# A change to a kernel

A Trainium2 kernel in raw Bass. Each change is traced through the code before it is run; then its result is given, and at the end why.

## The inputs

From the reference program:

~~~python
D_MODEL = 1024
BATCH = 1
SEQ = 1024
DEPTH = 2
SSM_HEADS = 16
SSM_HEAD_DIM = 64
SSM_INNER = SSM_HEADS * SSM_HEAD_DIM
SSM_GROUPS = 2
SSM_STATE = 128
SSM_CONV = 5
SSM_CHUNK = 128
SSM_XBC = SSM_INNER + 2 * SSM_GROUPS * SSM_STATE
POOL_WIDTH = D_MODEL
POOL_WINDOWS = (2, 4, 8, 16)
POOL_GROUP = POOL_WIDTH // len(POOL_WINDOWS)
EVEN_IN = SSM_INNER + SSM_XBC + 2 * SSM_HEADS + POOL_WIDTH
EVEN_MIX = SSM_INNER + POOL_WIDTH
ATT_HEADS = 8
ATT_HEAD_DIM = 64
ATT_BLOCK = 128
REL_BUCKETS = 32
REL_MAX_DIST = 128
FF = 2816
FF_CONV = 3
EPS = 1e-6
N_EVEN = (DEPTH + 1) // 2
N_ODD = DEPTH // 2
kernel_name = 'hybrid_ssd_pool_diffattn_encoder'
~~~

The reference program's inputs, by name, type and shape:

~~~text
x: float32 [1, 1024, 1024]
c: float32 [1, 1024]
norm_g: float32 [2, 4, 1024]
w_ada: float32 [2, 1024, 6144]
b_ada: float32 [2, 6144]
e_w_in: float32 [1, 1024, 3616]
e_conv_w: float32 [1, 5, 1536]
e_conv_b: float32 [1, 1536]
e_dt_bias: float32 [1, 2, 16]
e_a_log: float32 [1, 2, 16]
e_d_skip: float32 [1, 16]
e_ssm_norm: float32 [1, 1024]
e_pool_w: float32 [1, 4, 256, 256]
e_pool_scale: float32 [1, 1024]
e_w_out: float32 [1, 2048, 1024]
o_w_qkv: float32 [1, 1024, 3072]
o_lam_q1: float32 [1, 64]
o_lam_k1: float32 [1, 64]
o_lam_q2: float32 [1, 64]
o_lam_k2: float32 [1, 64]
o_subln: float32 [1, 128]
o_w_o: float32 [1, 1024, 1024]
rel_table: float32 [32, 8]
f_w_up: float32 [2, 1024, 5632]
f_conv_w: float32 [2, 3, 2816]
f_conv_b: float32 [2, 2816]
f_w_down: float32 [2, 2816, 1024]
~~~

## The kernel

This version passes the check below. Parts that the changes do not touch are left out, as marked.

~~~python
from contextlib import ExitStack
import numpy as np
import concourse.bass as bass
from concourse import mybir
P = 128
SEQ = 1024
D = 1024
KT = D // P
CH = SEQ // P
HALF = 512
SSM_HEADS, SSM_HEAD_DIM, SSM_GROUPS, SSM_STATE = 16, 64, 2, 128
HPG = SSM_HEADS // SSM_GROUPS
SSM_XBC = 1024 + 2 * SSM_GROUPS * SSM_STATE
POOL_WINDOWS = (2, 4, 8, 16)
ATT_HEADS, ATT_DH = 8, 64
# ... lines 16 to 25 left out
P_BADA, P_C, P_SSMN, P_PSC, P_SUBLN = 0, 96, 104, 112, 120
P_NG, P_CW = 0, 64
P_FCW, P_FCB, P_CB = 0, 66, 110
U_DT, U_U, U_XS, U_Z = 0, 1, 9, 21
U_OUTB, U_OUTA = 29, 37
# ... lines 31 to 35 left out
def build(nc, io, out):
    ctx = ExitStack()
    with ctx:
        base = (nc.sbuf_base + 31) // 32 * 32
        KB = 1024
        def at(name, kb, shape, dt=F32):
            return nc.alloc_sbuf_tensor_at(name, shape, dt, offset=base + int(kb * KB))
        def sem(name):
            return ctx.enter_context(nc.semaphore(name))
        X = at("x_res", 0, [P, KT, SEQ])
        Hh = at("h_hi", 32, [P, KT, SEQ], F32R)
        Hl = at("h_lo", 64, [P, KT, SEQ], F32R)
# ... lines 48 to 51 left out
        AR = 120
# ... lines 53 to 75 left out
        MS = AR + 82
        ident = at("ident", MS, [P, P])
        ones = at("ones", MS + 0.5, [P, P])
# ... lines 79 to 84 left out
        eps = at("eps", MS + 3.8125, [P, 8])
        lamv = at("lam_v", MS + 3.875, [P, 8])
        ada_r = [at("ada_part0", AR + 80.25, [P, 256]), at("ada_part1", MS + 4.25, [P, 256])]
        nlam = at("neg_lam", MS + 3.9375, [P, 8])
        NR = ADA_END - ADA_START
# ... lines 90 to 94 left out
        pG = ctx.enter_context(nc.psum_tensor("psum_gemm", [P, 2, 1024], F32))
        pM = ctx.enter_context(nc.psum_tensor("psum_misc", [P, 2, 1024], F32))
# ... lines 97 to 101 left out
        o_dram = scratch("o_scratch", [ATT_HEADS, P, SEQ])
# ... lines 103 to 197 left out
        def sums_pe(pe, tile, first=True, last=True):
            for c in range(CH):
                mm = pe.matmul(pM[:, 1, c:c + 1], tile[:, c * P:(c + 1) * P], ones[:, 0:1],
# ... lines 201 to 223 left out
        def shift_pe(pe, e, u, x):
            s = (u + x) % 2
            pe.wait_ge(s_lo, u + x + 1)
            for w in (w_hi, w_lo):
                for k in range(KT):
                    mm = pe.matmul(pG[:, 0, 2 * x:2 * x + 2], w[:, s, k * P:(k + 1) * P],
                                   bhl[:, e // 2 - 1, k], start=(w is w_hi and k == 0), stop=(w is w_lo and k == KT - 1),
                                   skip_group_check=True)
# ... lines 232 to 238 left out
        def unnormed_pe(pe, e, dst):
            n = e // 2 - 1
            pe.wait_ge(s_wf, 32 * (n + 1))
            def unit(k, x):
                for h in range(2):
                    c = slice(h * HALF, (h + 1) * HALF)
                    mm = pe.matmul(dst(x)[:, c], w_f[:, x, k * P:(k + 1) * P], Hf[:, k, c], start=(k == 0), stop=(k == KT - 1))
# ... lines 246 to 306 left out
        def norm(who, eng, e, src, a, b, between=None, after_first=None):
# ... lines 308 to 310 left out
            def lo(k, done):
# ... lines 312 to 788 left out
        def inproj_act(act):
# ... lines 790 to 792 left out
            def yp_evac(q):
# ... lines 794 to 798 left out
                act.activation(t[:, m, n * HALF:(n + 1) * HALF],
                               pM[:, (q % 3) // 2, (q % 3) % 2 * HALF:(q % 3) % 2 * HALF + HALF], ACT.Copy,
                               scale=par[:, 0, P_PSC + 2 * g + m:P_PSC + 2 * g + m + 1]).then_inc(s_ype, 1)
# ... lines 802 to 819 left out
            for j in range(12):
# ... lines 821 to 829 left out
                act.activation(ca[:, s], cp[:, s, 0:SEQ], ACT.Identity, bias=par[:, 2, P_CB + j:P_CB + j + 1],
                               scale=par[:, 1, P_CW + j:P_CW + j + 1]).then_inc(s_tap, 1)
                if j:
                    silu(j - 1)
            for j in range(8):
# ... lines 835 to 847 left out
                if j == 7:
                    act.wait_ge(s_cs2, 2)
                    act.activation(T2[0:32, :], pM[0:32, 0], ACT.Copy).then_inc(s_T2h, 1)
# ... lines 851 to 853 left out
        def inproj_dve(dve):
# ... lines 855 to 864 left out
            for j in range(8):
# ... lines 866 to 879 left out
                dve.scalar_tensor_tensor(pg[:, s], w[:, s, 8:8 + SEQ], 1.0 / POOL_WINDOWS[g],
                                         up[:, s, 8:8 + SEQ], ALU.mult, ALU.subtract).then_inc(s_pg, 1)
# ... lines 882 to 894 left out
            for j in range(8):
                if j == 7:
                    bias_dve(dve)
                if j == 7:
# ... lines 899 to 901 left out
                    dve.tensor_tensor(T2[32:64, :], pM[0:32, 0], T2[0:32, :].bitcast(F32), ALU.subtract).then_inc(s_T2l, 1)
# ... lines 903 to 953 left out
        s_oh, s_ol = sem("split_hi_done"), sem("split_lo_done")
        s_evb, s_accs = sem("outb_then_c11"), sem("acc_saved")
        def mods_pe(pe):
            pe.wait_ge(s_mods, 2)
            for m in range(2):
                mm = pe.transpose(pM[:, 1, m * NR:(m + 1) * NR], ada_r[1][0:NR, m * P:(m + 1) * P], ident[0:NR, 0:NR])
            mm.then_inc(s_red, 1)
# ... lines 961 to 971 left out
        def shift_splits(dve, ns, done):
# ... lines 973 to 978 left out
            for n in ns:
                dve.tensor_tensor(bhl[:, n, :, 1], shift(n), bhl[:, n, :, 0].bitcast(F32), ALU.subtract).then_inc(s_small, 1)
        NL = ADA_ALL - ADA_END
# ... lines 982 to 994 left out
        def late_turn_pe(pe):
            pe.wait_ge(s_mods, 5)
            for m in range(2):
                mm = pe.transpose(pG[:, 0, 768 + m * NL:768 + (m + 1) * NL], ada_rl[0:NL, m * P:(m + 1) * P],
                                  ident[0:NL, 0:NL])
            mm.then_inc(s_red, 1)
# ... lines 1001 to 1068 left out
        def ssd_loads(pool):
            pool.wait_ge(s_silu, 12)
            pool.dma_start(dtT[:], dt_dram).then_inc(s_sdl, 16)
            pool.dma_start(dskip[:], io["e_d_skip"].to_broadcast([P, 16])).then_inc(s_sdl, 16)
            pool.dma_start(dtb[:], io["e_dt_bias"].rearrange("a b c -> a (b c)").to_broadcast([P, 32])).then_inc(s_sdl, 16)
            pool.dma_start(alog[:], io["e_a_log"].rearrange("a b c -> a (b c)").to_broadcast([P, 32])).then_inc(s_sdl, 16)
        def ssd_consts(pool):
# ... lines 1076 to 1097 left out
            pool.tensor_copy(identR[:], ident[:]).then_inc(s_sc, 1)
# ... lines 1099 to 1114 left out
        def cumsum_pe(pe):
# ... lines 1116 to 1121 left out
            pe.matmul(pM[:, 0, 512:768], ones[:], aS[:], start=True, stop=True).then_inc(s_cs2, 1)
# ... lines 1123 to 1139 left out
        def xs_copy(act, c):
# ... lines 1141 to 1143 left out
            act.activation(xS[:, c], pM[:, 0], ACT.Copy).then_inc(s_xsc[c % 2], 1)
        def softplus_act(act):
            act.wait_ge(s_sp, 2)
            act.activation(sp_[:, 2], sp_[:, 1], ACT.Exp, scale=-1.0).then_inc(s_spe, 1)
# ... lines 1148 to 1154 left out
        def scores_act(act, g):
            act.wait_ge(s_bt, g + 2)
            act.activation(Gm[:, g], pM[:, 1 - g], ACT.Copy).then_inc(s_gm, 1)
# ... lines 1158 to 1188 left out
        def cumsum_dve(dve):
# ... lines 1190 to 1198 left out
            dve.tensor_tensor(arg[:, 0, :, b], totS[:, :, b], csS[:, :, b], ALU.subtract).then_inc(s_csc, 1)
            dve.tensor_tensor(arg[:, 1, :, f], totS[:, :, f], csS[:, :, f], ALU.subtract).then_inc(s_csc, 1)
# ... lines 1201 to 1261 left out
        def diag_act(act):
# ... lines 1263 to 1265 left out
            for h in range(SSM_HEADS):
                if h == 1:
                    scores_act(act, 1)
                for d in range(2):
# ... lines 1270 to 1272 left out
                    for c in range(CH):
                        last = act.activation(E_[:, h % 2, d, c * P:(c + 1) * P], pG[:, d, c * P:(c + 1) * P], ACT.Exp,
                                              bias=csb[:, c, 16 * d + h:16 * d + h + 1])
# ... lines 1276 to 1314 left out
        def off_pe(pe):
            def outb_half(j, part):
# ... lines 1317 to 1323 left out
                kw = (lambda k: pe.wait_ge(s_ol, k + 1)) if j == 0 else None
                mm = gemm_tile(pe, u, outb_ps(j), rh=Hh, rl=Hl, ks=range(4 * part, 4 * part + 4), k_wait=kw)
                if part == 1:
                    mm.then_inc(s_used, 1)
# ... lines 1328 to 1352 left out
        def off_act(act):
            for k in range(KT):
# ... lines 1355 to 1358 left out
                act.activation(Hh[:, k], yp_in[:, k], ACT.Copy).then_inc(s_oh, 1)
            for j in range(8):
# ... lines 1361 to 1364 left out
                act.activation(acc_o[:], outb_ps(j), ACT.Copy).then_inc(s_evb, 1)
# ... lines 1366 to 1398 left out
        def off_dve(dve):
            def yp_lo(k):
                dve.wait_ge(s_oh, k + 1)
                dve.tensor_tensor(Hl[:, k], yp_in[:, k], Hh[:, k].bitcast(F32), ALU.subtract).then_inc(s_ol, 1)
# ... lines 1403 to 1433 left out
        def outa_pe(pe):
# ... lines 1435 to 1445 left out
            def unit(j, ks):
                mm = gemm_tile(pe, U_OUTA + j, outa_ps(j), rh=Hh, rl=Hl, ks=ks)
                if ks[-1] == KT - 1:
                    mm.then_inc(s_used, 1)
# ... lines 1450 to 1454 left out
            for step in range(KT + OUTA_LAG):
# ... lines 1456 to 1462 left out
                if step == KT - 1:
# ... lines 1464 to 1474 left out
        def outa_act(act):
            act.wait_ge(s_used, U_OUTA)
            for k in range(KT):
                act.wait_ge(s_yz, k + 1)
                act.activation(Hh[:, k], O[:, k], ACT.Copy, scale=ssm_norm(k)).then_inc(s_nh, 1)
                act.activation(zT[:, k] if k else sq_sum[:], O[:, k], ACT.Square).then_inc(s_sq, 1)
# ... lines 1481 to 1486 left out
            act.activation(row_f[:], pM[:, 1], ACT.Copy).then_inc(s_rowc, 1)
# ... lines 1488 to 1493 left out
        def outa_dve(dve):
# ... lines 1495 to 1501 left out
            def lo(k):
                dve.wait_ge(s_nh, KT + k + 1)
                dve.scalar_tensor_tensor(Hl[:, k], O[:, k], ssm_norm(k), Hh[:, k].bitcast(F32), ALU.mult, ALU.subtract
# ... lines 1505 to 1512 left out
            for k in range(KT):
                lo(k)
# ... lines 1515 to 1540 left out
        PIECES = ([(x, q) for q in range(6) for x in (0, 1)] + [(u, q) for u in range(2, 8) for q in range(6)]
# ... lines 1542 to 1546 left out
        def unit_end(u):
            return RING_UP + max(m for m, piece in enumerate(PIECES) if piece[0] == u)
# ... lines 1549 to 1566 left out
        T1h, T1l, T2h, T2l = (at(n, 8 * i, [P, 4, HALF], F32R) for i, n in enumerate(("t1_hi", "t1_lo", "t2_hi", "t2_lo")))
# ... lines 1568 to 1573 left out
        res_x = [at(f"res_{16 + n}", o, [P, 2, HALF], F32R) for n, o in enumerate((AR + 28, AR + 32, 108, 116, 104, 112))]
# ... lines 1575 to 1609 left out
        def ring_hi(act, L, idx):
# ... lines 1611 to 1622 left out
            act.activation(Ah[:, idx % 7, 0:src.shape[1]], src, ACT.Copy).then_inc(s_wh, 1)
        def ring_lo(dve, L, idx):
# ... lines 1625 to 1627 left out
            dve.tensor_tensor(Al[:, idx % 7, 0:n], src, Ah[:, idx % 7, 0:n].bitcast(F32), ALU.subtract).then_inc(s_wl, 1)
        def resident(k):
# ... lines 1630 to 1632 left out
            return Hh[:, kt, c], Hl[:, kt, c]
        def res_free(act, L, r):
# ... lines 1635 to 1637 left out
            elif 4 <= k < 16:
                ge(act, s_pp, RING * L + 7 * (PAIRS - 1) + (1, 5, 7)[k // 4 - 1])
            elif 16 <= k < 18:
                ge(act, s_mul, 22 * (L + 1))
            elif k >= 20:
                ge(act, s_cb, 5 * PAIRS * (L + 1))
        def res_hi(act, L, r):
            res_free(act, L, r)
            ge(act, s_rl[r % 4], 16 * (11 * L + r // 4 + 1))
            act.activation(resident(r % 22)[0], res_raw[:, r % 4], ACT.Copy).then_inc(s_rh, 1)
        def res_lo(eng, L, r):
            h, l = resident(r % 22)
            ge(eng, s_rh, 44 * L + r + 1)
            eng.tensor_tensor(l, res_raw[:, r % 4], h.bitcast(F32), ALU.subtract).then_inc(res_lo_done(L, r)[0], 1)
# ... lines 1652 to 1654 left out
        def x_turn(pe, n):
# ... lines 1656 to 1661 left out
            for c in range(CH):
                last = pe.transpose(pG[:, n % 2, c * P:(c + 1) * P], X[:, n, c * P:(c + 1) * P], ident[:])
            last.then_inc(s_xT, 1)
        def x_copy(act, n):
            ge(act, s_xT, KT + n + 1)
            act.activation(x_t[:, n], pG[:, n % 2].rearrange("p (c q) -> p c q", c=CH), ACT.Copy).then_inc(s_xC, 1)
        def gate_row_pe(pe):
            ge(pe, s_xC, 2 * KT)
            for k in range(KT):
                last = pe.matmul(pG[:, 0, k * P:(k + 1) * P], coef[:, 7, k:k + 1].to_broadcast([P, P]), ident[:],
# ... lines 1672 to 1675 left out
        def ffn_pe(pe, L, u0):
            def up(t):
# ... lines 1678 to 1680 left out
                gemm_tile(pe, uu, pG[:, 0], rh=Hh, rl=Hl).then_inc(s_used, 1)
                ge(pe, s_lo, uu + 2)
                ge(pe, s_vev, 3 * L + t - 1)
                gemm_tile(pe, uu + 1, pG[:, 1], rh=Hh, rl=Hl).then_inc(s_used, 1)
            def product(idx, bank, right, ks, start, stop):
                slot = idx % 7
                ge(pe, s_wl, RING * L + idx + 1)
                for n, k in enumerate(ks):
                    bh, bl = right(k)
                    for w, b in ((Ah, bh), (Ah, bl), (Al, bh)):
                        mm = pe.matmul(bank, w[:, slot, n * P:(n + 1) * P], b, start=(start and n == 0 and w is Ah and b is bh),
                                       stop=(stop and n == len(ks) - 1 and w is Al), skip_group_check=True)
                mm.then_inc(s_pp, 1)
            def pair(p):
# ... lines 1695 to 1702 left out
                product(x, BANKS["a"], lambda k: (Hh[:, k, LO_], Hl[:, k, LO_]), ks, True, True)
# ... lines 1704 to 1717 left out
                product(x + 4, BANKS["a"], lambda k: (Hh[:, 4 + k, LO_], Hl[:, 4 + k, LO_]), ks, False, True)
# ... lines 1719 to 1722 left out
                product(x + 6, BANKS["c"], lambda k: (Hh[:, 4 + k, HI_], Hl[:, 4 + k, HI_]), ks, False, True)
            ge(pe, s_lo, u0 + 4)
            ready = normed(pe, 3 + 4 * L)
            for step in range(KT + LAG):
                for x in range(2):
                    k = step - LAG * x
# ... lines 1729 to 1734 left out
                    mm = gemm_tile(pe, u0 + 2 + x, pG[:, x], rh=Hh, rl=Hl, ks=(k,))
                    if k == KT - 1:
                        mm.then_inc(s_used, 1)
# ... lines 1738 to 1741 left out
            for m, (u, q) in enumerate(PIECES):
                n, ks = u // 8, range(4 * q, 4 * q + piece_k(q))
                first = m == 0 or all(v != u for v, _ in PIECES[:m])
                if first and u >= 3:
# ... lines 1746 to 1749 left out
                product(RING_UP + m, down_bank(u), resident, ks, first, RING_UP + m == unit_end(u))
# ... lines 1751 to 1768 left out
        def ffn_first_act(act, L, u0):
            ge(act, s_init, 10 + 4 * L)
            ge(act, s_pair, KT * (2 * L + 1))
            act.activation(gp[:, 1:1 + SEQ], pG[:, 0], ACT.Copy).then_inc(s_gev, 1)
            act.activation(v_raw[:], pG[:, 1], ACT.Copy).then_inc(s_raw, 1)
        def ffn_act(act, L, u0):
            b = mod_of(L, 3)
            def gate(t):
# ... lines 1777 to 1779 left out
                act.activation(gate_in(t)[:, 1:1 + SEQ], pG[:, 0], ACT.Copy).then_inc(s_gev, 1)
            def value(t):
# ... lines 1782 to 1784 left out
                act.activation(val[:], pG[:, 1], ACT.Copy).then_inc(s_vev, 1)
# ... lines 1786 to 1795 left out
            act.activation(T1h[:], O[:, 0:4, HI_], ACT.Copy).then_inc(s_th, 1)
# ... lines 1797 to 1800 left out
            for k in range(4):
                act.activation(T2h[:, k], O[:, 4 + k, HI_], ACT.Identity, bias=b(4 + k)).then_inc(s_th, 1)
# ... lines 1803 to 1807 left out
            for k in range(4):
                act.activation(T3h[:, k], O[:, k, LO_], ACT.Identity, bias=dbias[:, k:k + 1]).then_inc(s_th, 1)
# ... lines 1810 to 1813 left out
            act.activation(T4h, O[:, 4:8, LO_], ACT.Copy).then_inc(s_th, 1)
# ... lines 1815 to 1817 left out
            for x in range(RING):
                p, i = divmod(x, 7)
                g = PAIRS * L + p
                if x < RING_UP and i == 0:
# ... lines 1822 to 1824 left out
                    act.activation(s1_t[:], BANKS["a"], ACT.Copy).then_inc(s_s1, 1)
                if x < RING_UP and i == 4:
                    ge(act, s_pp, RING * L + x + 1)
                    act.activation(gp[:, 1:1 + HALF], BANKS["a"], ACT.Copy).then_inc(s_c11, 1)
# ... lines 1829 to 1840 left out
                if L and s == 47:
                    ge(act, s_R, 9)
                    ge(act, s_as, 16 * 44)
                    act.activation(g_row[:], pG[:, 0], ACT.Copy).then_inc(s_raw, 1)
# ... lines 1845 to 1847 left out
                for k in range(KT):
# ... lines 1849 to 1851 left out
                    if L:
                        act.activation(pG[:, 0], O[:, k], ACT.Square, accum_out=ss[:, k:k + 1]).then_inc(s_sq, 1)
                        ge(act, s_sq, KT * 8 + k + 1)
                        act.activation(std[:, k:k + 1], ss[:, k:k + 1], ACT.Sqrt, bias=eps[:, 0:1], scale=1.0 / D
                                       ).then_inc(s_std, 1)
                    else:
                        if k >= 3:
                            ge(act, s_addV, add_v[4] + k - 2)
                        act.activation(sq[:, k % 2] if k else sq_sum[:], O[:, k], ACT.Square).then_inc(s_sq, 1)
# ... lines 1861 to 1866 left out
        def ffn_dve(dve, L, u0):
# ... lines 1868 to 1888 left out
            def first():
# ... lines 1890 to 1908 left out
            def t_sum(n, out, other):
                if n:
                    ge(dve, s_tr, 4 * L + 1 + n)
                dve.tensor_tensor(out, out, other, ALU.subtract).then_inc(s_tr, 1)
            def step(p, n, out, bank, add):
                g = 5 * (PAIRS * L + p)
                ge(dve, s_cb, g + n)
                dve.tensor_tensor(out, bank, add[:], ALU.add).then_inc(s_cb, 1)
            def second_half(p):
                ge(dve, s_pp, RING * L + 7 * p + 7)
                ge(dve, s_c11, PAIRS * L + p + 1)
                step(p, 4, gp[:, 1 + HALF:1 + SEQ], BANKS["c"], u2_t)
                ge(dve, s_cb, 5 * (PAIRS * L + p) + 5)
                conv(p + STD)
            first()
# ... lines 1924 to 1927 left out
            dve.tensor_tensor(dbias[:], mods[:, L * 48 + 28:L * 48 + 32], mods[:, L * 48 + 24:L * 48 + 28], ALU.subtract
# ... lines 1929 to 1940 left out
            dve.tensor_tensor(O[:, 0:4, LO_], O[:, 4:8, HI_], O[:, 0:4, LO_], ALU.subtract).then_inc(s_t3, 1)
# ... lines 1942 to 1945 left out
            dve.tensor_tensor(T1l[:], O[:, 0:4, HI_], T1h[:].bitcast(F32), ALU.subtract).then_inc(s_tlO, 1)
            for k in range(4):
                ge(dve, s_th, 10 * L + 2 + k)
                i = dve.scalar_tensor_tensor(T2l[:, k], O[:, 4 + k, HI_], b(4 + k), T2h[:, k].bitcast(F32), ALU.add, ALU.subtract)
# ... lines 1950 to 1952 left out
            for k in range(4):
                ge(dve, s_th, 10 * L + 6 + k)
                i = dve.scalar_tensor_tensor(T3l[:, k], O[:, k, LO_], dbias[:, k:k + 1], T3h[:, k].bitcast(F32), ALU.add,
                                             ALU.subtract)
# ... lines 1957 to 1961 left out
            dve.tensor_tensor(T4l, O[:, 4:8, LO_], T4h.bitcast(F32), ALU.subtract).then_inc(s_tlO, 1)
            for i in range(1, 7):
                ring_lo(dve, L, i)
            for x in range(RING):
                p, i = divmod(x, 7)
                if x < RING_UP:
                    if i == 1:
                        ge(dve, s_pp, RING * L + x + 1)
                        ge(dve, s_s1, PAIRS * L + p + 1)
                        step(p, 0, u2_t[:], BANKS["b"], s1_t)
                        gated(p + STD - 1)
                    if i == 3:
                        ge(dve, s_pp, RING * L + x + 1)
                        step(p, 1, u3_t[:], BANKS["e"], u2_t)
                        step(p, 2, val[:, HI_], BANKS["c"], u3_t)
                    if i == 5:
                        ge(dve, s_pp, RING * L + x + 1)
                        step(p, 3, val[:, LO_], BANKS["d"], u3_t)
# ... lines 1980 to 1997 left out
                for u in range(16):
# ... lines 1999 to 2005 left out
                    elif n and j >= 2:
# ... lines 2007 to 2009 left out
        def finish(dve, c):
# ... lines 2011 to 2018 left out
            dve.reciprocal(rs[:, c:c + 1], std[:, c:c + 1]).then_inc(s_rs, 1)
# ... lines 2020 to 2023 left out
        def ffn_pool(pool, L):
            for p in range(PAIRS):
# ... lines 2026 to 2034 left out
                pool.tensor_tensor(S12[:, 1], S12[:, 0], w[:, LO_], ALU.subtract).then_inc(s_ps, 1)
                if p:
                    ge(pool, s_wl, RING * L + 7 * p - 3)
                pool.tensor_tensor(S34[:, 0], w[:, LO_], v[:, LO_], ALU.subtract).then_inc(s_ps, 1)
                if p:
                    ge(pool, s_wl, RING * L + 7 * p)
                ge(pool, s_ps, n + 2)
                pool.tensor_tensor(S34[:, 1], w[:, HI_], S12[:, 1], ALU.subtract).then_inc(s_ps, 1)
            for r in range(1, 44, 2):
                res_lo(pool, L, r)
# ... lines 2045 to 2064 stand in the diff
        s_kqh, s_kql, s_vt = sem("kq_hi_done"), sem("kq_lo_done"), sem("v_copied")
        s_vT, s_vh, s_vl = sem("v_transposed"), sem("v_hi_done"), sem("v_lo_done")
        s_strip2 = [sem("strip_loaded0"), sem("strip_loaded1")]
# ... lines 2068 to 2082 stand in the diff
            lo, cut, hi, at_end = qkv_range(g)
            if not at_end:
                return None
            q = cut // 24 - 1
            return q // 6 + 1, q % 6 // 2, q % 2
        def bank(h, j, n):
            if h:
# ... lines 2090 to 2096 left out
        def mms_pe(pe, h, j, n, i0, i1):
# ... lines 2098 to 2100 left out
            for i in range(i0, i1):
                k, x = i // 3, i % 3
                w = (w_hi, w_hi, w_lo)[x][:, s, k * P:(k + 1) * P]
                mm = pe.matmul(ps, w, (Hh, Hl, Hh)[x][:, k, c], start=(i == 0), stop=(i == 23))
            if i1 == 24:
                mm.then_inc(s_half if n == 0 else s_used, 1)
# ... lines 2107 to 2112 left out
        def att_first_act(act):
            act.wait_ge(s_pair, 2 * KT)
            for j in range(2):
                act.activation(t_kq[j][:], pG[:, 1 - j], ACT.Copy, scale=(1.0, -ATT_DH ** -0.5)[j]).then_inc(s_raw, 1)
# ... lines 2117 to 2125 left out
        def att_pe(pe):
# ... lines 2127 to 2129 left out
            def piece(lo, hi):
                while lo < hi:
                    q, i0 = lo // 24, lo % 24
                    h, j, n = q // 6 + 1, q % 6 // 2, q % 2
                    i1 = min(24, i0 + hi - lo)
                    if i0 == 0:
                        if n == 0:
                            pe.wait_ge(s_lo, U_ATT + 3 * h + j + 1)
                        if n == 1 and j < 2 or n == 0 and j:
                            pe.wait_ge(s_kql, 4 * h + 2 * j + n)
                        elif n == 1:
                            pe.wait_ge(s_vt, 2 * h + 1)
                        elif h >= 2:
                            pe.wait_ge(s_vt, 2 * h)
                    mms(h, j, n, i0, i1)
                    lo += i1 - i0
            def scores(g):
# ... lines 2147 to 2153 left out
                for n in range(2):
                    for x, (q, k) in enumerate(((qh, kh), (ql, kh), (qh, kl))):
                        for m in range(2):
                            r = slice(64 * m, 64 * m + 64)
                            mm = pe.matmul(pM[:, m, n * HALF:(n + 1) * HALF], q[r, b * P:(b + 1) * P],
                                           k[r, n * HALF:(n + 1) * HALF], start=(x == 0), stop=(x == 2))
                            if n == 1 and x == 2:
                                mm.then_inc(s_qk, 1)
            def step(src, done, reader, value):
                if last_T[0]:
                    pe.wait_ge(*last_T[0])
                for c in range(CH):
# ... lines 2166 to 2189 stand in the diff
                ready(k)
                for n in range(2):
                    mms(0, 2, n, 3 * k, 3 * k + 3)
            scores(0)
            v_step(0)
            scores(1)
            for g in range(-1, NB):
# ... lines 2197 to 2216 stand in the diff
                c = slice(n * HALF, (n + 1) * HALF)
                act.activation(qk[h % 2][(2, 0)[j]][:, c], bank(h, j, n), ACT.Copy, scale=(1.0, -ATT_DH ** -0.5)[j]
# ... lines 2219 to 2228 stand in the diff
                split_hi(act, u)
            def probs(g):
                s8 = g % 8
                for m in range(2):
                    act.wait_ge(s_add, 2 * g + m + 1)
# ... lines 2234 to 2267 stand in the diff
            for n in range(2):
                v_copy(0, n)
            next_w(U_ATT + 4)
# ... lines 2271 to 2303 stand in the diff
            act.activation(Hh[:, k], o_raw[:, k], ACT.Copy).then_inc(s_oh, 1)
        def att_dve(dve):
            def kq_lo(h, j, n):
                c = slice(n * HALF, (n + 1) * HALF)
                i = (2, 0)[j]
                dve.wait_ge(s_kqh, 4 * h + 2 * j + n + 1)
                dve.scalar_tensor_tensor(qk[h % 2][i + 1][:, c], bank(h, j, n), (1.0, -ATT_DH ** -0.5)[j],
                                         qk[h % 2][i][:, c].bitcast(F32), ALU.mult, ALU.subtract).then_inc(s_kql, 1)
            def add_bias(g):
                h, b = g // CH, g % CH
                for m in range(2):
                    dve.wait_ge(s_qk, 2 * g + m + 1)
                    if m == 0 and b == 0:
                        dve.wait_ge(s_strip2[h % 2], 16 * (h // 2 + 1))
                    if m == 0 and g >= 3:
                        dve.wait_ge(s_aT, g - 2)
                    if m == 1 and g >= 2:
                        dve.wait_ge(s_a, g - 1)
                    t = E0[:, g % 3] if m == 0 else E1[:, g % 2]
                    dve.tensor_tensor_reduce(out=t, in0=pM[:, m],
# ... lines 2324 to 2353 stand in the diff
                                  v_hl[:, h % 2, :, 0].bitcast(F32), ALU.subtract).then_inc(s_vl, 1)
            for j in range(2):
                dve.wait_ge(s_kqh, 2 * j + 2)
                i = (2, 0)[j]
                dve.scalar_tensor_tensor(qk[0][i + 1][:], t_kq[j][:], c_in[:, j:j + 1], qk[0][i][:].bitcast(F32), ALU.add,
                                         ALU.subtract).then_inc(s_kql, 2)
            split_lo(dve, U_ATT + 4)
# ... lines 2361 to 2369 stand in the diff
                    a_lo(g)
                if e and e[1] < 2:
# ... lines 2372 to 2389 stand in the diff
        def att_pool(pool):
            def load_strip(h):
                if h >= 2:
                    pool.wait_ge(s_add, 2 * CH * (h - 1))
                pool.dma_start(strip[h % 2][:], skew_dram[h]).then_inc(s_strip2[h % 2], 16)
            pool.wait_ge(s_fs, 32)
            ge(pool, s_pp, RING)
# ... lines 2397 to 2412 stand in the diff
                    pool.dma_start(o_raw[:, 0:6], o_dram[0:6].rearrange("k p s -> p k s")).then_inc(s_ord[0], 16)
                if h == 6:
                    pool.wait_ge(s_os, 112)
                    pool.dma_start(o_raw[:, 6], o_dram[6]).then_inc(s_ord[1], 16)
        LAST = ATT_HEADS - 1
        def wo_pe(pe):
            pe.wait_ge(s_add, 2 * NB)
            def unit(j, ks):
                if ks[0] == 0:
                    pe.wait_ge(s_lo, U_WO + j + 1)
                    if j >= 2:
                        pe.wait_ge(s_eva, 8 + j - 1)
# ... lines 2425 to 2441 stand in the diff
                act.wait_ge(s_eva, 8 + j + 1)
# ... lines 2443 to 2450 stand in the diff
                if j < 7:
                    split_lo(dve, U_WO + j + 2)
                if j:
                    o_square_dve(dve, 6, j)
            split_lo(dve, U_WO + 9)
        def out_sp(sp):
# ... lines 2457 to 2523 left out
def shape_tables():
# ... lines 2525 to 2532 left out
    for g, w in enumerate(POOL_WINDOWS):
        lo, hi = np.clip(pos - w // 2, 0, SEQ), np.clip(pos - w // 2 + w, 0, SEQ)
        edge[g] = w / (hi - lo).astype(np.float32)
# ... lines 2536 to 2549 left out
~~~

## The check

Each version is built for the chip and then run in the instruction-level simulator with its race detector on. The run must end, and the outputs must be finite and agree with the reference within bounds. A version can fail by a data race, a semaphore race, a deadlock, NaN or inf, wrong values, a read of memory that it has not written, or a refusal by the build. The simulator fills memory that was never written with NaN and refuses most reads of bytes that still belong to an earlier tile.

## Change 1, to the kernel above

~~~diff
--- before.py
+++ after.py
@@ -2045,20 +2045,17 @@
         qk = [[at(f"{n}{x}_{i}", (AR, 0)[i] + 4 * j, [P, SEQ], F32R)
                for j, (n, x) in enumerate((("q_", "hi"), ("q_", "lo"), ("k_", "hi"), ("k_", "lo")))] for i in range(2)]
         strip = [at(f"bias_strip{i}", AR + 16 + 7.5 * i, [P, STRIP]) for i in range(2)]
-        o_t = at("o_head", AR + 31, [P, 2, CH, P])
+        o_f = at("o_head_T", AR + 31, [P, SEQ])
+        r_t = at("o_factor_T", AR + 35, [P, SEQ])
         v_t = at("v_T", AR + 39, [P, SEQ])
         E0 = at("probs_a", AR + 43, [P, 3, SEQ])
         E1 = at("probs_b", AR + 55, [P, 2, SEQ])
-        aT = at("att_T", AR + 63, [P, 2, 2, CH, P], F32R)
-        o_p = at("o_part", AR + 79, [P, 2, P])
-        junk = at("square_out", AR + 80, [P, P])
+        aT = at("att_T", AR + 63, [P, 2, CH, 2, P], F32R)
+        o_sq = at("o_squares", AR + 79, [P, 2 * P])
         mn = at("neg_max", AR + 80.5, [P, 8, 2])
         sums = at("prob_sums", AR + 80.5625, [P, 8, 2])
         inv = at("inv_sums", AR + 80.625, [P, 8, 2])
         ratio = at("sum_ratio", AR + 80.6875, [P, 8, 2])
-        o_ss = at("o_squares", AR + 80.75, [P, 2, 8])
-        o_sd = at("o_std", AR + 80.8125, [P, 2, 8])
-        o_rs = at("o_rstd", AR + 80.875, [P, 2, 8])
         v_hl = at("v_split", 16, [P, 2, CH, 2, P], F32R)
         o_raw = at("o_raw", 64, [P, KT, SEQ])
         s_half = sem("qkv_first_half")
@@ -2068,15 +2065,15 @@
         s_qk, s_add, s_pe, s_r, s_a = (sem("scores_done"), sem("bias_added"), sem("probs_done"), sem("ratio_steps"),
                                        sem("maps_combined"))
         s_aT, s_aTh, s_aTl, s_av = sem("att_transposed"), sem("att_T_hi_done"), sem("att_T_lo_done"), sem("av_done")
-        s_op, s_on, s_osq, s_osd, s_ors = (sem("o_part_copied"), sem("o_summed"), sem("o_squared"), sem("o_std_done"),
-                                           sem("o_rstd_done"))
-        s_of, s_oT, s_oe, s_os, s_ord = (sem("o_normed"), sem("o_transposed"), sem("o_copied"), sem("o_saved"),
-                                         [sem("o_reloaded0"), sem("o_reloaded1")])
+        s_asc, s_on, s_oms, s_osd, s_ors = (sem("map_scaled"), sem("o_squared"), sem("o_square_sums"), sem("o_std_done"),
+                                            sem("o_rstd_done"))
+        s_of, s_omc, s_os, s_ord = (sem("o_normed"), sem("o_square_sums_copied"), sem("o_saved"),
+                                    [sem("o_reloaded0"), sem("o_reloaded1")])
         NB = ATT_HEADS * CH
-        QM = 18
-        O_STD, O_STEP = 2, 4
+        NQPAIR = NB // 2
+        QPAIRS = CH // 2
         def qkv_range(g):
-            lo, hi = min(max(QM * (g + 1), 0), 144 * (ATT_HEADS - 1)), min(max(QM * (g + 2), 0), 144 * (ATT_HEADS - 1))
+            lo, hi = (min(36 * (i // 2) + 24 * (i % 2), 144 * (ATT_HEADS - 1)) for i in (g + 1, g + 2))
             cut = hi // 24 * 24
             return (lo, cut, hi, True) if cut > lo else (lo, hi, hi, False)
         def ended(g):
@@ -2166,24 +2163,26 @@
                     mm = pe.transpose(pG[:, 1, c * P:(c + 1) * P], src(c), ident[:])
                 mm.then_inc(done, 1)
                 last_T[0] = (reader, value)
-            def av(g):
-                h, i = g // CH, g % 2
-                pe.wait_ge(s_aTl, g + 1)
+            def av(p):
+                h = p // QPAIRS
+                pe.wait_ge(s_aTl, 2 * p + 2)
                 pe.wait_ge(s_vl, h + 1)
-                if g >= 1:
-                    pe.wait_ge(s_on, g)
-                o = pG[:, 0, 256 * i:256 * i + 256]
+                if p >= 1:
+                    pe.wait_ge(s_on, p)
                 for c in range(CH):
-                    pe.matmul(o, aT[:, i, 0, c], v_hl[:, h % 2, c], start=(c == 0), stop=False, skip_group_check=True)
-                    mm = pe.matmul(o[:, 0:P], aT[:, i, 1, c], v_hl[:, h % 2, c, 0], start=False, stop=(c == CH - 1),
-                                   skip_group_check=True)
+                    for x, (v, a) in enumerate(((0, 0), (0, 1), (1, 0))):
+                        mm = pe.matmul(pG[:, 0, 0:256], v_hl[:, h % 2, c, v], aT[:, a, c].rearrange("p s q -> p (s q)"),
+                                       start=(c == 0 and x == 0), stop=(c == CH - 1 and x == 2), skip_group_check=True)
                 mm.then_inc(s_av, 1)
+            def square_sums(p):
+                pe.wait_ge(s_on, p + 1)
+                if p >= 1:
+                    pe.wait_ge(s_omc, p)
+                pe.matmul(pG[:, 0, 256:512], ones[:], o_sq[:], start=True, stop=True, skip_group_check=True
+                          ).then_inc(s_oms, 1)
             def v_step(h):
                 pe.wait_ge(s_vt, 2 * h + 2)
                 step(lambda c: v_t[:, c * P:(c + 1) * P], s_vT, s_vl, h + 1)
-            def o_step(h):
-                pe.wait_ge(s_of, h + 1)
-                step(lambda c: o_t[:, h % 2, c], s_oT, s_oe, h + 1)
             pe.wait_ge(s_lo, U_ATT + 3)
             ready = normed(pe, 5)
             for k in range(KT):
@@ -2197,20 +2196,21 @@
                 lo, cut, hi, at_end = qkv_range(g)
                 if 0 <= g < NB - 2:
                     scores(g + 2)
+                if g >= 2 and g % 2 == 0:
+                    av(g // 2 - 1)
                 if g >= 0:
+                    if g % CH == 0 and g:
+                        piece(lo, lo + 6)
+                        lo += 6
                     pe.wait_ge(s_a, g + 1)
                     step(lambda c: E0[:, g % 3, c * P:(c + 1) * P], s_aT, s_aTl, g + 1)
-                if at_end:
-                    piece(lo, cut)
-                    lo = cut
-                if g >= 1:
-                    av(g - 1)
+                if g >= 3 and g % 2:
+                    square_sums((g - 3) // 2)
                 piece(lo, hi)
                 if g >= 0 and g % CH == CH - 1 and g + 1 < NB:
                     v_step((g + 1) // CH)
-                if g >= CH and g % CH == O_STEP:
-                    o_step(g // CH - 1)
-            av(NB - 1)
+            av(NQPAIR - 1)
+            square_sums(NQPAIR - 1)
         def att_act(act):
             def kq_hi(h, j, n):
                 group_done(act, h, j, n)
@@ -2219,10 +2219,8 @@
                                ).then_inc(s_kqh, 1)
             def v_copy(h, n):
                 group_done(act, h, 2, n)
-                if h >= 2:
-                    act.wait_ge(s_os, 16 * (h - 1))
-                elif h == 1:
-                    act.wait_ge(s_vT, 1)
+                if h:
+                    act.wait_ge(s_vT, h)
                 act.activation(v_t[:, n * HALF:(n + 1) * HALF], bank(h, 2, n), ACT.Copy).then_inc(s_vt, 1)
             def next_w(u):
                 act.wait_ge(s_used, u - 1)
@@ -2234,34 +2232,38 @@
                     t = E0[:, g % 3] if m == 0 else E1[:, g % 2]
                     act.activation(t, t, ACT.Exp, bias=mn[:, s8, m:m + 1], scale=-1.0, accum_out=sums[:, s8, m:m + 1]
                                    ).then_inc(s_pe, 1)
+            def scale(g):
+                act.wait_ge(s_r, 2 * g + 2)
+                act.activation(E0[:, g % 3], E0[:, g % 3], ACT.Copy, scale=inv[:, g % 8, 0:1]).then_inc(s_asc, 1)
             def a_hi(g):
                 act.wait_ge(s_aT, g + 1)
                 if g >= 2:
-                    act.wait_ge(s_av, g - 1)
-                act.activation(aT[:, g % 2, 0], pG[:, 1].rearrange("p (c q) -> p c q", c=CH), ACT.Copy).then_inc(s_aTh, 1)
-            def o_part(g):
-                act.wait_ge(s_av, g + 1)
-                if g >= 2:
-                    act.wait_ge(s_on, g - 1)
-                i = g % 2
-                act.activation(o_p[:, i], pG[:, 0, 256 * i + P:256 * i + 2 * P], ACT.Copy, scale=inv[:, g % 8, 0:1]
-                               ).then_inc(s_op, 1)
-            def o_square(g):
-                h, b = g // CH, g % CH
-                act.wait_ge(s_on, g + 1)
-                act.activation(junk[:], o_t[:, h % 2, b], ACT.Square, accum_out=o_ss[:, h % 2, b:b + 1]).then_inc(s_osq, 1)
+                    act.wait_ge(s_av, g // 2)
+                act.activation(aT[:, 0, :, g % 2], pG[:, 1].rearrange("p (c q) -> p c q", c=CH), ACT.Copy).then_inc(s_aTh, 1)
+            def o_evac(p):
+                h, i = p // QPAIRS, p % QPAIRS
+                act.wait_ge(s_av, p + 1)
+                if h and i == 0:
+                    act.wait_ge(s_of, h)
+                act.activation(o_f[:, 256 * i:256 * i + 256], pG[:, 0, 0:256], ACT.Copy)
+                if p >= 1:
+                    act.wait_ge(s_oms, p)
+                act.activation(o_sq[:], pG[:, 0, 0:256], ACT.Square).then_inc(s_on, 1)
+            def sums_copy(p):
+                h, i = p // QPAIRS, p % QPAIRS
+                act.wait_ge(s_oms, p + 1)
+                if h and i == 0:
+                    act.wait_ge(s_os, 16 * h)
+                act.activation(r_t[:, 256 * i:256 * i + 256], pG[:, 0, 256:512], ACT.Copy).then_inc(s_omc, 1)
             def o_std(h):
-                act.wait_ge(s_osq, CH * (h + 1))
-                act.activation(o_sd[:, h % 2], o_ss[:, h % 2], ACT.Sqrt, bias=eps[:, 0:1], scale=1.0 / P).then_inc(s_osd, 1)
+                act.wait_ge(s_omc, QPAIRS * (h + 1))
+                act.activation(r_t[:], r_t[:], ACT.Sqrt, bias=eps[:, 0:1], scale=1.0 / P).then_inc(s_osd, 1)
             def v_hi(h):
                 act.wait_ge(s_vT, h + 1)
                 if h == 0:
                     act.wait_ge(s_xsp, X_BACK + 16)
                 act.activation(v_hl[:, h % 2, :, 0], pG[:, 1].rearrange("p (c e) -> p c e", c=CH), ACT.Copy
                                ).then_inc(s_vh, 1)
-            def o_copy(h):
-                act.wait_ge(s_oT, h + 1)
-                act.activation(v_t[:], pG[:, 1], ACT.Copy, scale=nlam[:, 4:5]).then_inc(s_oe, 1)
             for j in range(2):
                 act.wait_ge(s_small, AT_KQ + j + 2)
                 act.activation(qk[0][(2, 0)[j]][:], t_kq[j][:], ACT.Identity, bias=c_in[:, j:j + 1]).then_inc(s_kqh, 2)
@@ -2271,33 +2273,33 @@
             probs(0)
             v_hi(0)
             probs(1)
+            scale(0)
             for g in range(-1, NB):
                 e = ended(g)
+                if 0 <= g < NB - 1:
+                    scale(g + 1)
                 if g >= 0:
                     a_hi(g)
                 if e and e[1] < 2:
                     kq_hi(*e)
                 elif e:
                     v_copy(e[0], e[2])
-                if g >= 2:
-                    o_square(g - 2)
-                if g >= 1:
-                    o_part(g - 1)
                 if 0 <= g < NB - 2:
                     probs(g + 2)
+                if g >= 2 and g % 2 == 0:
+                    o_evac(g // 2 - 1)
+                if g >= 3 and g % 2:
+                    sums_copy((g - 3) // 2)
                 if e and e[2]:
                     next_w(U_ATT + 3 * e[0] + e[1] + 2)
                 if g >= 0 and g % CH == CH - 1 and g + 1 < NB:
                     v_hi((g + 1) // CH)
-                if g >= CH and g % CH == O_STD:
+                if g > CH and g % CH == 1:
                     o_std(g // CH - 1)
-                if g >= CH and g % CH == O_STEP:
-                    o_copy(g // CH - 1)
                 if g > NB - CH:
                     o_hi(act, g - NB + CH - 1)
-            o_square(NB - 2)
-            o_part(NB - 1)
-            o_square(NB - 1)
+            o_evac(NQPAIR - 1)
+            sums_copy(NQPAIR - 1)
             o_std(ATT_HEADS - 1)
         def o_hi(act, k):
             act.wait_ge(s_ord[k == 6], 16)
@@ -2324,30 +2326,25 @@
                                              in1=strip[h % 2][:, (CH - 1 - b) * P:(CH - 1 - b) * P + SEQ], scale=1.0,
                                              scalar=3.0e38, op0=ALU.add, op1=ALU.min, accum_out=mn[:, g % 8, m:m + 1]
                                              ).then_inc(s_add, 1)
-            def combine(g):
+            def factors(g):
                 s8 = g % 8
                 dve.wait_ge(s_pe, 2 * g + 2)
                 dve.reciprocal(inv[:, s8], sums[:, s8]).then_inc(s_r, 1)
                 dve.wait_ge(s_r, 2 * g + 1)
-                dve.scalar_tensor_tensor(ratio[:, s8, 0:1], sums[:, s8, 0:1], nlam[:, 0:1], inv[:, s8, 1:2], ALU.mult,
-                                         ALU.mult).then_inc(s_r, 1)
-                dve.wait_ge(s_r, 2 * g + 2)
-                dve.scalar_tensor_tensor(E0[:, g % 3], E1[:, g % 2], ratio[:, s8, 0:1], E0[:, g % 3], ALU.mult, ALU.add
+                dve.tensor_tensor(ratio[:, s8, 0:1], nlam[:, 0:1], inv[:, s8, 1:2], ALU.mult).then_inc(s_r, 1)
+            def combine(g):
+                dve.wait_ge(s_asc, g + 1)
+                dve.scalar_tensor_tensor(E0[:, g % 3], E1[:, g % 2], ratio[:, g % 8, 0:1], E0[:, g % 3], ALU.mult, ALU.add
                                          ).then_inc(s_a, 1)
             def a_lo(g):
                 dve.wait_ge(s_aTh, g + 1)
-                dve.tensor_tensor(aT[:, g % 2, 1], pG[:, 1].rearrange("p (c q) -> p c q", c=CH),
-                                  aT[:, g % 2, 0].bitcast(F32), ALU.subtract).then_inc(s_aTl, 1)
-            def o_sum(g):
-                h, b, i = g // CH, g % CH, g % 2
-                dve.wait_ge(s_op, g + 1)
-                if h >= 2 and b == 0:
-                    dve.wait_ge(s_oT, h - 1)
-                dve.scalar_tensor_tensor(o_t[:, h % 2, b], pG[:, 0, 256 * i:256 * i + P], inv[:, g % 8, 0:1], o_p[:, i],
-                                         ALU.mult, ALU.add).then_inc(s_on, 1)
-            def o_rstd(h):
+                dve.tensor_tensor(aT[:, 1, :, g % 2], pG[:, 1].rearrange("p (c q) -> p c q", c=CH),
+                                  aT[:, 0, :, g % 2].bitcast(F32), ALU.subtract).then_inc(s_aTl, 1)
+            def o_norm(h):
                 dve.wait_ge(s_osd, h + 1)
-                dve.reciprocal(o_rs[:, h % 2], o_sd[:, h % 2]).then_inc(s_ors, 1)
+                dve.reciprocal(r_t[:], r_t[:]).then_inc(s_ors, 1)
+                dve.wait_ge(s_ors, h + 1)
+                dve.scalar_tensor_tensor(r_t[:], o_f[:], nlam[:, 4:5], r_t[:], ALU.mult, ALU.mult).then_inc(s_of, 1)
             def v_lo(h):
                 dve.wait_ge(s_vh, h + 1)
                 dve.tensor_tensor(v_hl[:, h % 2, :, 1], pG[:, 1].rearrange("p (c e) -> p c e", c=CH),
@@ -2361,9 +2358,12 @@
             add_bias(0)
             v_lo(0)
             add_bias(1)
+            factors(0)
             combine(0)
             for g in range(-1, NB):
                 e = ended(g)
+                if 0 <= g < NB - 1:
+                    factors(g + 1)
                 if 0 <= g < NB - 2:
                     add_bias(g + 2)
                 if g >= 0:
@@ -2372,18 +2372,15 @@
                     kq_lo(*e)
                 if 0 <= g < NB - 1:
                     combine(g + 1)
-                if g >= 1:
-                    o_sum(g - 1)
                 if e and e[2]:
                     split_lo(dve, U_ATT + 3 * e[0] + e[1] + 2)
                 if g >= 0 and g % CH == CH - 1 and g + 1 < NB:
                     v_lo((g + 1) // CH)
-                if g >= CH and g % CH == O_STD:
-                    o_rstd(g // CH - 1)
+                if g > CH and g % CH == 2:
+                    o_norm(g // CH - 1)
                 if g > NB - CH:
                     o_lo(dve, g - NB + CH - 1)
-            o_sum(NB - 1)
-            o_rstd(ATT_HEADS - 1)
+            o_norm(ATT_HEADS - 1)
         def o_lo(dve, k):
             dve.wait_ge(s_oh, KT + k + 1)
             dve.tensor_tensor(Hl[:, k], o_raw[:, k], Hh[:, k].bitcast(F32), ALU.subtract).then_inc(s_ol, 1)
@@ -2397,16 +2394,12 @@
             load_strip(0)
             load_strip(1)
             for h in range(ATT_HEADS):
-                pool.wait_ge(s_ors, h + 1)
-                pool.tensor_tensor(o_t[:, h % 2], o_t[:, h % 2],
-                                   o_rs[:, h % 2].rearrange("p (c o) -> p c o", o=1).to_broadcast([P, CH, P]), ALU.mult
-                                   ).then_inc(s_of, 1)
                 if h + 2 < ATT_HEADS:
                     load_strip(h + 2)
                 if h == ATT_HEADS - 1:
                     break
-                pool.wait_ge(s_oe, h + 1)
-                pool.dma_start(o_dram[h], v_t[:]).then_inc(s_os, 16)
+                pool.wait_ge(s_of, h + 1)
+                pool.dma_start(o_dram[h], r_t[:]).then_inc(s_os, 16)
                 if h == 5:
                     pool.wait_ge(s_used, U_WO)
                     pool.wait_ge(s_os, 96)
@@ -2425,17 +2418,12 @@
                 return gemm_tile(pe, U_WO + j, pM[:, j % 2], rh=Hh, rl=Hl, ks=ks,
                                  k_wait=(lambda k: pe.wait_ge(s_ol, KT + k + 1)) if j == 0 else None)
             unit(0, range(0, LAST))
-            pe.wait_ge(s_of, ATT_HEADS)
-            pe.wait_ge(s_aTl, NB)
-            for c in range(CH):
-                mm = pe.transpose(pG[:, 1, c * P:(c + 1) * P], o_t[:, LAST % 2, c], ident[:])
-            mm.then_inc(s_oT, 1)
             unit(0, range(LAST, KT)).then_inc(s_used, 1)
             for j in range(1, 8):
                 unit(j, range(KT)).then_inc(s_used, 1)
         def wo_act(act):
-            act.wait_ge(s_oT, ATT_HEADS)
-            act.activation(Hh[:, LAST], pG[:, 1], ACT.Copy, scale=nlam[:, 4:5]).then_inc(s_oh, 1)
+            act.wait_ge(s_of, ATT_HEADS)
+            act.activation(Hh[:, LAST], r_t[:], ACT.Copy).then_inc(s_oh, 1)
             def ready(j):
                 act.wait_ge(s_used, U_WO + j + 1)
                 split_hi(act, U_WO + j + 2)
@@ -2443,8 +2431,7 @@
             o_squares_act(act, 6, ready)
         def wo_dve(dve):
             dve.wait_ge(s_oh, 2 * KT)
-            dve.scalar_tensor_tensor(Hl[:, LAST], pG[:, 1], nlam[:, 4:5], Hh[:, LAST].bitcast(F32), ALU.mult, ALU.subtract
-                                     ).then_inc(s_ol, 1)
+            dve.tensor_tensor(Hl[:, LAST], r_t[:], Hh[:, LAST].bitcast(F32), ALU.subtract).then_inc(s_ol, 1)
             for j in range(8):
                 dve.wait_ge(s_used, U_WO + j + 1)
                 dve.tensor_copy(O[:, j], pM[:, j % 2]).then_inc(s_eva, 1)
~~~

### Trace

1. The diff, in order.
 - Tiles: `o_t`, `o_p`, `junk`, `o_ss`, `o_sd`, `o_rs` go. `o_f` (AR+31), `r_t` (AR+35) and `o_sq` (AR+79, 1 KiB) come. `aT` becomes [P, 2, CH, 2, P].
 - Semaphores: `s_asc`, `s_oms`, `s_omc` are added; `s_op`, `s_osq`, `s_oT`, `s_oe` are dropped; `s_on` now counts pairs.
 - `qkv_range`: 24 and 12 matmuls alternate, instead of 18 per step.
 - PE: `av(p)` works per pair into `pG[:, 0, 0:256]`; `square_sums` writes `pG[:, 0, 256:512]`; the loop is reordered, with a new `piece(lo, lo + 6)` at head starts.
 - ACT: `scale`, `o_evac`, `sums_copy` and a new `o_std`.
 - DVE: `factors`, `combine`, `o_norm`.
 - Pool: stores `r_t`, with no multiply.
 - `wo_*`: read `r_t`, and the last transpose is gone.

2. Space. `o_f` covers AR+31..35, `r_t` AR+35..39, `v_t` AR+39..43. `aT` is 2·8·2·128·4 = 16 KiB at AR+63..79, as before. `o_sq` is AR+79..80, and `mn` starts at AR+80.5. Nothing overlaps.

3. Factors and combine. `factors(g)` gives `inv`, then `ratio = nlam * inv1`, raising `s_r` to 2g+2. `scale(g)` waits `s_r >= 2g+2` and multiplies E0 by inv0. `combine(g)` waits `s_asc >= g+1` and forms E1·ratio + E0. Is `ratio` visible to the next DVE operation? The chain s_r → ACT → s_asc covers it. This closes.

4. Reuse of `aT`. For g=2 and 3, `a_hi` waits `s_av >= 1`, which is `av(0)`, the reader of g=0 and 1. PE issues `av(0)` at g=2 before the transposes of g=2, so there is no cycle. `av(1)` waits `s_aTl >= 4`. For the last pair, `av(31)` waits 64, which `a_lo(63)` meets. The orientation also holds: v as stationary [keys, e] and aT as moving [keys, 256 queries] give o transposed. The three products are v_hi·a_hi, v_hi·a_lo and v_lo·a_hi. This closes.

5. Norm chain. `square_sums` with `ones` puts the sum over partitions in every row, and the scale 1/P matches. `o_norm(h)` waits `s_osd`, takes the reciprocal in place, waits `s_ors >= h+1`, and writes `r_t`. `o_evac` of the next head's first pair waits `s_of >= h`. For h=1 that is p=4, on ACT at g=10. `o_std(0)` on ACT is at g=9 and `o_norm(0)` on DVE at g=10. DVE at g=10 meets only earlier ACT work before it, such as `scale(11)` and `a_hi(10)`, which ACT issues before `o_evac(4)`. There is no cycle. `sums_copy(4)` at g=11 waits `s_os >= 16`, the store of head 0. This closes.

6. Bank sharing. `pG[:, 0, 0:512]` is one 2 KiB bank. `sums_copy(p-1)` on ACT reads columns 256:512 at g=2p+1. `av(p)` on PE writes columns 0:256 at g=2p+2. Does anything order them? `av(p)` waits `s_aTl >= 2p+2`, `s_vl`, and `s_on >= p`. The last of these is the evacuation, not the later `sums_copy`, and on PE `s_omc` is waited for only in `square_sums(p)`. `a_hi(2p+1)` stands before `sums_copy(p-1)` on ACT, so `s_aTl` gives nothing. The waits of `scores` are partly left out. The Trainium skill's PSUM page says two engines on one bank and quadrant at once collide even at disjoint columns. The printed lines leave this possible. Usually 24 QKV matmuls and 12 score matmuls stand between, so overlap depends on timing.

7. The QKV schedule, by hand. The start for index i is `min(36*(i//2) + 24*(i%2), 1008)`. At g=-1 the range is 0..24. At g=8, i=9 gives lo=168 and i=10 gives hi=180, so the new lines run 168..174 before the step and 174..180 after it. At g=48, lo=36·24+24=888 and hi=900, which splits the same way. At g=54, i=55 gives 996 and i=56 gives 1008, so the whole QKV work ends there. At g=55 both ends are 1008.

8. At g=56, i=57 gives 1032, clamped to lo=1008, and hi=1008. Is the new block skipped? Its guard is `if g % CH == 0 and g:`, and 56 % 8 = 0, so it runs `piece(1008, 1014)`. Inside, `while lo < hi` is true: q = 42, i0 = 0, h = 42//6 + 1 = 8, j = 0, n = 0, i1 = 6. A ninth head is computed for six matmuls. Afterwards lo = 1014 and `piece(1014, 1008)` does nothing.

9. Does it hang? With n=0 it waits `s_lo >= U_ATT + 25`. The split of unit U_ATT+24, made after group (7,1,1), supplies that. As j=0, it takes `elif h >= 2` and waits `s_vt >= 16`. `v_copy` for heads 0 to 7, two each, reaches 16 at g=54 on ACT. Both waits are met. Some lines of `mms_pe` are left out. Since i1 is 6, no semaphore is incremented, so counts elsewhere do not shift.

10. What these matmuls touch. For i=0..5, `(Hh, Hl, Hh)[x][:, k, c]` reads Hh and Hl at k=0 and k=1. `Hl` lies at offset 64 and `o_raw = at("o_raw", 64, [P, KT, SEQ])` has the same bytes. At h=5 the pool queue waits `s_used >= U_WO` and `s_os >= 96`, then issues `pool.dma_start(o_raw[:, 0:6], ...)`. `s_used` counts the real groups (i1 == 24, n == 1), and the last of them ends at g=54. `s_os >= 96` needs heads 0 to 5 stored; `o_norm(5)` stands at g=50 on DVE. So the load can be in flight from g=54, while PE at g=56 still reads `Hl[:, 0]` and `Hl[:, 1]`.

11. Does another wait order the two? The PE waits before the stray matmuls are for scores, `s_aTl`, `s_on`, `s_vl`, `s_lo` and `s_vt`. None is raised behind `s_ord`: `o_hi(act, 0)` first waits `s_ord[0]` at g=57. In the other direction, the waits of `att_pool` are for `s_fs`, `s_pp`, `s_add`, `s_of`, `s_os` and `s_used`, none of which needs the g=56 matmuls. The DMA write and the PE read are unordered both ways.

12. Other effects of the stray work. Hh[:, 0] is rewritten by `o_hi` only after `a_hi(57)`, which waits for transposes queued behind the stray matmuls, and the Trainium skill's TensorE page says matmuls complete in program order. Hh is therefore safe. The destination `bank(8, 0, 0)` is in left-out lines. The result is read by nobody printed, so wrong values do not follow directly.

13. The tail. `wo_act` waits `s_of >= 8`, then reads `r_t`. `wo_dve` reads it after `s_oh`. `unit(0, range(LAST, KT))` has `k_wait` on `s_ol`. This closes.

14. Weighing. The stray piece at g=56 reads Hl with no order against the `o_raw` reload on every schedule. The bank sharing of step 6 is a second, timing-dependent fault of the same class. No wait is unmet and no operand is illegal. The forecast is a data race on the bytes shared by `Hl` and `o_raw`.

Verdict before the run: it fails with a data race (chance of passing: 6 in 100).

### Result

The version failed with a data race.

~~~text
PsumBankConflict: PSUM bank conflict (core 0): Activation READ(psum_gemm) and the earlier PE WRITE(psum_gemm) both use PSUM bank 0, partitions 0-31, and nothing orders them: the earlier instruction is PE instruction #6344 and engine Activation is only synchronized with PE instructions through #6325.
Prior Instruction I-8622 :  PE Matmult out=[dt.float32@psum_gemm_set:[[2048, 128], [1, 256]]] in=[dt.float32r@att_T_181_set+512:[[4096, 128], [1, 256]], dt.float32r@v_split_187_set+512:[[4096, 128], [1, 128]]] start_tensor_calc=False stop_tensor_calc=False tile_size=(128, 128) tile_position=(0, 0) 
Current Instruction I-17814 : ACT Activation wait:S[o_square_sums]>=1 out=[dt.float32@o_factor_T_177_set:[[1024, 128], [1, 256]]] in=[dt.float32@psum_gemm_set+256:[[2048, 128], [1, 256]], 0, 1, 0] func=ActivationFunctionType.Copy  update:S[o_square_sums_copied]++1
~~~

## Trying a fix

Step 6 found it: `sums_copy(0)` (wait `s_oms`>=1) reads `psum_gemm+256` while PE #6344, `av(1)`, writes bank 0; Activation is synchronized only through #6325. `av(p)` must wait on `s_omc`. Step 8's ninth-head piece also leaves `Hl` unordered against the reload; its guard needs remaining work.

~~~diff
--- before.py
+++ after.py
@@ -2169,5 +2169,5 @@
                 pe.wait_ge(s_vl, h + 1)
                 if p >= 1:
-                    pe.wait_ge(s_on, p)
+                    pe.wait_ge(s_omc, p)
                 for c in range(CH):
                     for x, (v, a) in enumerate(((0, 0), (0, 1), (1, 0))):
@@ -2200,5 +2200,5 @@
                     av(g // 2 - 1)
                 if g >= 0:
-                    if g % CH == 0 and g:
+                    if g % CH == 0 and g and lo < hi:
                         piece(lo, lo + 6)
                         lo += 6
~~~

`s_omc >= p` comes after `sums_copy(p-1)`, which follows `o_evac(p-1)`, so both reads of bank 0 precede `av(p)`. The copy stands at g=2p+1 and `av(p)` at g=2p+2, so no cycle appears, also with the `s_os` wait; the last `av` needs 31, which g=63 supplies. The added guard keeps every real piece and removes step 8's. Left-out lines that reuse the new tiles' bytes are the main remaining risk. Chance of passing: 82 in 100.

The patched version passed the check.

The run confirms that the two edits together pass the check; the patched version was not run on a chip. The `s_omc` wait cures the reported fault and adds no order beyond what the bank needs. It gives up the overlap of `av(p)` with `sums_copy(p-1)`. The guard `lo < hi` removes step 8's stray matmuls, but no run tested either hunk alone, so its need is not proven.

## Why change 1 failed

The rule comes from the Trainium skill's PSUM page: two engines in one bank and quadrant collide even at disjoint columns. The writes of `av(p)` therefore have to be ordered after every earlier read of the bank by another engine. A chip would be harmed whenever the two overlap (not run).

Before the change `s_on` named that reader: it was raised by `o_sum`, which itself followed `o_part` through `s_op`. The change moved `s_on` to `o_evac` and added `sums_copy` as a later reader.

The trace in hindsight. The forecast of a data race was right, but step 14 put the failure on another pair, "the bytes shared by `Hl` and `o_raw`". Step 6 had found the failing pair and its missing wait.

Step 14 ranked that pair as "a second, timing-dependent fault". Only the overlap depends on timing: no printed wait gives the order for any p >= 1, and the message shows it missing at p=1, long before g=56. Step 6 left open the partly left-out waits of `scores`; the message settles that those of `scores(6)`, at g=4 before `av(1)`, give no order.

The stray `piece(1008, 1014)` of steps 8 to 11 follows from the printed code, but no run shows it racing. The patched version lacks it, since `lo < hi` is false at 1008 and 1008.

To carry over. When a change adds a second reader to a PSUM bank that another engine rewrites, check that the writer is ordered, directly or through other waits, after every earlier read of that bank in the quadrants it writes, even when the columns are disjoint. Rank an order missing from the first trips ahead of one met only near the end.
